# A change to a kernel

A Trainium2 kernel in raw Bass. Each change is traced through the code before it is run; then its result is given, and at the end why.

## The inputs

From the reference program:

~~~python
D_MODEL = 1024
BATCH = 1
SEQ = 512
DEPTH = 1
D_MIX = D_MODEL
GLA_WIDTH = D_MIX // 2
GLA_HEADS = 4
GLA_DV = GLA_WIDTH // GLA_HEADS
GLA_DK = GLA_DV // 2
GLA_KW = GLA_HEADS * GLA_DK
GLA_GATE_RANK = 16
GLA_TAU = 16.0
GLA_CHUNK = 64
ATT_WIDTH = D_MIX - GLA_WIDTH
ATT_HEADS = 8
ATT_HD = ATT_WIDTH // ATT_HEADS
ROT_DIM = ATT_HD // 4
ROPE_THETA = 500000.0
DILATED_PATTERNS = ((128, 1), (512, 4), (2048, 16))
ATT_BLOCK = 128
D_FF = 2816
EPS = 1e-6
IN_SIZES = (GLA_KW, GLA_KW, GLA_WIDTH, GLA_WIDTH, GLA_GATE_RANK, ATT_WIDTH, ATT_WIDTH, ATT_WIDTH)
D_IN = GLA_KW * 2 + GLA_WIDTH * 2 + GLA_GATE_RANK + ATT_WIDTH * 3
kernel_name = "hymba_gla_dilated_macaron_layer"
_drawn_inputs = setup_inputs
def setup_inputs(seed: int = 0) -> dict:
    key = jax.random.key(seed)
    ks = jax.random.split(key, 20)
    f32 = jnp.float32
    def nrm(k, shape, fan_in):
        return jax.random.normal(k, shape, f32) * (fan_in ** -0.5)
    def gain(k, shape):
        return 1.0 + 0.02 * jax.random.normal(k, shape, f32)
    x = jax.random.normal(ks[0], (BATCH, SEQ, D_MODEL), f32)
    positions = jnp.broadcast_to(jnp.arange(SEQ, dtype=jnp.int32)[None, :], (BATCH, SEQ))
    return {
        "x": x,
        "positions": positions,
        "ffn1_norm": gain(ks[1], (DEPTH, D_MODEL)),
        "ffn1_w1": nrm(ks[2], (DEPTH, D_MODEL, D_FF), D_MODEL),
        "ffn1_w3": nrm(ks[3], (DEPTH, D_MODEL, D_FF), D_MODEL),
        "ffn1_w2": nrm(ks[4], (DEPTH, D_FF, D_MODEL), D_FF),
        "mix_norm": gain(ks[5], (DEPTH, D_MODEL)),
        "w_in": nrm(ks[6], (DEPTH, D_MODEL, D_IN), D_MODEL),
        "gla_w_a2": nrm(ks[7], (DEPTH, GLA_GATE_RANK, GLA_KW), GLA_GATE_RANK),
        "gla_b_a": 0.01 * jax.random.normal(ks[8], (DEPTH, GLA_KW), f32),
        "gla_out_norm": gain(ks[9], (DEPTH, GLA_WIDTH)),
        "att_out_norm": gain(ks[10], (DEPTH, ATT_WIDTH)),
        "w_out": nrm(ks[11], (DEPTH, D_MIX, D_MODEL), D_MIX),
        "ffn2_norm": gain(ks[12], (DEPTH, D_MODEL)),
        "ffn2_w1": nrm(ks[13], (DEPTH, D_MODEL, D_FF), D_MODEL),
        "ffn2_w3": nrm(ks[14], (DEPTH, D_MODEL, D_FF), D_MODEL),
        "ffn2_w2": nrm(ks[15], (DEPTH, D_FF, D_MODEL), D_FF),
        "final_norm": gain(ks[16], (D_MODEL,)),
    }
def setup_inputs(seed=0):
    import zlib
    import numpy as np
    out = dict(_drawn_inputs(seed))
    spreads = {}
    factors = {'ffn1_norm': 4.655,
     'gla_b_a': 25.91,
     'gla_out_norm': 156.916,
     'att_out_norm': 87.273,
     'ffn2_norm': 25.359,
     'final_norm': 23.348}
    for name, (base, spread) in spreads.items():
        noise = np.random.default_rng([zlib.crc32(name.encode()), seed]).standard_normal(out[name].shape)
        drawn = base * np.exp(spread * noise) if base else spread * noise
        out[name] = __import__('jax').numpy.asarray(drawn.astype(out[name].dtype))
    for name, factor in factors.items():
        out[name] = (out[name] * factor).astype(out[name].dtype)
    return out
~~~

## The kernel

This version passes the check below. Parts that the changes do not touch are left out, as marked.

~~~python
import math
from contextlib import ExitStack
import numpy as np
import concourse.bass as bass
from concourse import mybir
F32 = mybir.dt.float32
F32R = mybir.dt.float32r
I32 = mybir.dt.int32
U32 = mybir.dt.uint32
ALU = mybir.AluOpType
ACT = mybir.ActivationFunctionType
P = 128
D = 1024
S = 512
KC = D // P
ST = S // P
# ... lines 17 to 19 left out
GLA_W, GLA_H, GLA_DV, GLA_DK, GLA_KW, GLA_RANK, CHUNK = 512, 4, 128, 64, 256, 16, 64
ATT_W, ATT_H, HD, ROT = 512, 8, 64, 16
NCH = S // CHUNK
EPS = 1e-6
# ... lines 24 to 26 left out
T_GQ, T_GK, T_GR, T_AQ, T_AK, T_GA = 0, 2, 4, 8, 9, 16
UP_W, A_W, V_W = 2 * D, 2 * D, 4 * S
# ... lines 29 to 32 left out
BANK_CREDIT = 4
WARM = 3
G_FFN1, G_MIX, G_FFN2, G_FINAL, G_GLA, G_ATT, G_BA = 0, 8, 16, 24, 32, 36, 40
N_GAINS = 42
C_ID, C_ONE, C_STRIP, C_TRI, C_SCAN, C_FREQ, C_SGN, C_EPS = 0, 128, 256, 768, 1280, 1792, 1793, 1794
N_CONST = 1795
# ... lines 39 to 47 stand in the diff
FAR = -1e30
def layer_program(nc, xT_in, positions, gains_in, up1, down1, w_proj, w_ga, w_v, w_a2, w_o, up2, down2,
                  const_in, outT):
    ctx = ExitStack()
    with ctx:
        def sb(name, shape, dt=F32, scope=ctx):
            return scope.enter_context(nc.sbuf_tensor(name, shape, dt))
        def sem(name):
            return ctx.enter_context(nc.semaphore(name))
# ... lines 57 to 64 left out
        projT = sb("projT", [P, 17, S], F32, mix_low)
# ... lines 66 to 71 left out
        cat_lo = sb("cat_lo", [P, GLA_H, S], F32R, cat_low)
        sb("over_cat_lo", [P, 17 - T_GR - GLA_H, S], F32, cat_low)
        cat_hi = sb("cat_hi", [P, GLA_H, S], F32R, cat_low)
# ... lines 75 to 77 left out
        h_hi = sb("h_hi", [P, KC, S], F32R)
        h_lo = sb("h_lo", [P, KC, S], F32R)
        w_hi = [sb(f"w_hi{j}", [P, UP_W], F32R) for j in range(2)]
        w_lo = [sb(f"w_lo{j}", [P, UP_W], F32R) for j in range(2)]
        x = sb("x", [P, KC, S])
        raw = [sb(f"raw{j}", [P, UP_W]) for j in range(2)]
        const = sb("const", [P, N_CONST])
        gains = sb("gains", [P, N_GAINS, 1])
        credit = sb("credit", [P, 1])
        wa2 = sb("wa2", [GLA_RANK, GLA_KW])
        rstd = sb("rstd", [P, S])
        rstd_tok = sb("rstd_tok", [P, ST])
        nrm = sb("nrm", [P, 3, ST])
# ... lines 91 to 95 left out
        ident = const[:, C_ID:C_ID + P]
        ones = const[:, C_ONE:C_ONE + P]
# ... lines 98 to 104 left out
        ffn_mem = {1: ffn_memory(1)}
        mix = ExitStack()
        v_att = sb("v_att", [P, ST, ATT_W], F32, mix)
        gt.append([gt1_0, sb("gt1_1", [P, S], F32, mix)])
        gt.append([sb(f"gt2_{p}", [P, S], F32, mix) for p in range(2)])
        negm = sb("negm", [P, 4 * ATT_H], F32, mix)
        den = sb("den", [P, 4 * ATT_H], F32, mix)
        rden = sb("rden", [P, 4 * ATT_H], F32, mix)
# ... lines 113 to 121 stand in the diff
        state = [sb(f"state{p}", [P, NCH, GLA_DV], F32, late) for p in range(2)]
# ... lines 123 to 128 stand in the diff
        early = ExitStack()
        sb("under_ffn1", [P, 2 * S], F32, early)
        pos_i = sb("pos_i", [P, S], I32, early)
# ... lines 132 to 135 left out
        ps = [ctx.enter_context(nc.psum_tensor(f"bank{b}", [P, S], F32)) for b in range(8)]
# ... lines 137 to 148 left out
        w_split = sem("w_split")
        tile_done = sem("tile_done")
        tile_out = sem("tile_out")
        v_half = sem("v_half")
        h_free = sem("h_free")
        h_round = sem("h_round")
        h_ready = sem("h_ready")
# ... lines 156 to 159 left out
        root_done = sem("root_done")
# ... lines 161 to 179 left out
        s_masked = sem("s_masked")
        exp_done = sem("exp_done")
        rden_done = sem("rden_done")
# ... lines 183 to 189 stand in the diff
        tail_done = sem("tail_done")
        et_done = sem("et_done")
# ... lines 192 to 201 stand in the diff
        gla_ln = sem("gla_ln")
        gla_rstd = sem("gla_rstd")
        gla_half = sem("gla_half")
        norm_diag_done = sem("norm_diag_done")
        rstd_wide = sem("rstd_wide")
        ag_done = sem("ag_done")
        ag_out = sem("ag_out")
# ... lines 209 to 215 stand in the diff
        block = ctx.enter_context(nc.Block())
        first_squares = [sumsq, square, rstd, ffn_mem[1][2], ffn_mem[1][3], rope_s, part, turn]
        FIRST_COLS = ((0, 2 * P), (2 * P, D))
# ... lines 219 to 221 left out
        def ffn_phases(u0, t0):
# ... lines 223 to 225 left out
                u0, t0 = u0 + b - a, t0 + 2 * (b - a)
                out.append(("down", u0, t0, KC, a))
                u0, t0 = u0 + KC, t0 + KC
# ... lines 229 to 234 stand in the diff
                    for kind, u0, _, n, a in ffn_phases(base, 0):
                        if u0 <= u < u0 + n:
                            return UP_W if kind == "up" else P * next(b - c for c, b in PARTS if c == a)
            return D if u == U_MIX else UP_W
        @block.sync
        def _(sp):
            def load(u, i, src):
                if not (isinstance(i, int) and u + 2 * i < 2):
                    sp.wait_ge(w_split, u - 1 + 2 * i)
                sp.dma_start(raw[u % 2][:, 0:src.shape[-1]], src).then_inc(w_in[u % 2], 16)
            def phase(u0, n, source):
                peeled = u0 == 0
                if peeled:
                    for j, (lo, hi) in enumerate(FIRST_COLS):
                        sp.dma_start(raw[0][:, lo:hi], source(0)[:, lo:hi]).then_inc(w_first[j], 16)
# ... lines 250 to 308 left out
        def _(act):
# ... lines 310 to 312 left out
            def split_next(u, i, tiles):
                if isinstance(i, int):
                    u, i = u + 2 * i, 0
                if u + 2 < N_UNITS:
                    act.wait_ge(tile_done, tiles)
                    split(u + 2, i, unit_size(u + 2))
            def round_h(layer, m, col):
                nc.scalar.activation(h_hi[:, m, :], x[:, m, :], ACT.Copy,
                                     scale=gains[:, col + m, :]).then_inc(h_round, 1)
# ... lines 322 to 392 left out
            for p in range(2):
                act.wait_ge(z_done, p + 1)
                nc.scalar.activation(gt[0][p][:], ps[5 - p][:], ACT.Identity,
                                     bias=gains[:, G_BA + p, :]).then_inc(z_out, 1)
# ... lines 397 to 427 left out
            def move_tile(n, w):
                t = T + 17 + 2 * n + w
                act.wait_ge(tile_done, t + 1)
                act.wait_ge(tile_out, BANK_CREDIT + t)
                nc.scalar.activation(projT[:, T_AQ + 2 * n + w, :], ps[w][:], ACT.Copy).then_inc(tile_out, 1)
            def square_gla(g):
                act.wait_ge(og_done, g + 1)
                nc.scalar.activation(o_gla[g][:], ps[4 + g][:], ACT.Copy).then_inc(og_copied, 1)
                nc.scalar.activation(sq_gla[g], ps[4 + g][:], ACT.Square).then_inc(og_squared, 1)
            square_gla(0)
            square_gla(1)
            move_tile(0, 0)
# ... lines 440 to 451 stand in the diff
                for e in range(2):
                    q = 2 * s + e
                    strip = probs[s % PROB_BUFS][e][:, 0:P * (s % 4 + 1)]
                    act.wait_ge(s_masked, q + 1)
                    nc.scalar.activation(strip, strip, ACT.Exp, bias=negm[:, q:q + 1], scale=-1.0,
                                         accum_out=den[:, q:q + 1]).then_inc(exp_done, 1)
            def move_probsT(s):
                width = P * (s % 4 + 1)
                for e in range(2):
# ... lines 461 to 517 stand in the diff
            act.wait_ge(sums_out, 5)
            nc.scalar.activation(nrm[:, 1, :], nrm[:, 0, :], ACT.Sqrt).then_inc(root_done, 1)
# ... lines 520 to 523 left out
        def _(dve):
            def split(u, i, size):
                dve.wait_ge(w_round, u + 1 + 2 * i)
                nc.vector.tensor_tensor(w_lo[u % 2][:, 0:size], raw[u % 2][:, 0:size],
                                        w_hi[u % 2][:, 0:size].bitcast(F32), ALU.subtract).then_inc(w_split, 1)
            def split_next(u, i):
                if isinstance(i, int):
                    u, i = u + 2 * i, 0
                if u + 2 < N_UNITS:
                    split(u + 2, i, unit_size(u + 2))
            def low_h(count, m, col):
                dve.wait_ge(h_round, count + 1)
                nc.vector.scalar_tensor_tensor(h_lo[:, m, :], x[:, m, :], gains[:, col + m, :],
                                               h_hi[:, m, :].bitcast(F32), ALU.mult, ALU.subtract).then_inc(h_ready, 1)
# ... lines 538 to 546 left out
            def reciprocal_root(root, n, out):
                dve.wait_ge(root_done, root + 1)
                nc.vector.reciprocal(out, out).then_inc(rstd_done, 1)
                dve.wait_ge(rstd_done, n + 1)
            def ffn(layer, base, tbase, g_hi, g_lo, gate, prod, norm_diag, next_gain):
                gb = FT * (layer // 2)
                for kind, u0, t0, n, a in ffn_phases(base, tbase):
                    def up(i, j, split_before=False):
# ... lines 555 to 566 left out
                        nc.vector.tensor_tensor(g_lo[:, f, :], prod[:], g_hi[:, f, :].bitcast(F32),
                                                ALU.subtract).then_inc(g_ready, 1)
                        dve.wait_ge(g_ready, gb + a + f + 1)
                    def down(i, j):
                        m = 2 * i + j
                        dve.wait_ge(tile_done, t0 + m + 1)
                        nc.vector.scalar_tensor_tensor(x[:, m, :], ps[4 + j][:], 0.5, x[:, m, :],
                                                       ALU.mult, ALU.add).then_inc(tile_out, 1)
                        if a:
                            if layer == 0:
                                low_h(8 + m, m, next_gain)
                            if not (layer == 2 and isinstance(i, int) and m == KC - 1):
                                add_square(layer + 1, m)
                        split_next(u0 + j, i)
# ... lines 581 to 587 stand in the diff
                        up(0, 0, True)
                        up(0, 1)
# ... lines 590 to 594 left out
            nc.vector.memset(credit[:], 0.0).then_inc(tile_out, BANK_CREDIT)
            nc.vector.memset(rope_c[:], 0.0).then_inc(warm_zero, 1)
            for m in range(KC):
                if m < 2:
                    lo, hi = FIRST_COLS[m]
                    dve.wait_ge(first_round, m + 1)
                    nc.vector.tensor_tensor(w_lo[0][:, lo:hi], raw[0][:, lo:hi], w_hi[0][:, lo:hi].bitcast(F32),
                                            ALU.subtract).then_inc(first_split, 1)
# ... lines 603 to 615 left out
            def chain(ins):
                steps[0] += 1
                ins.then_inc(dve_step, 1)
                dve.wait_ge(dve_step, steps[0])
# ... lines 620 to 623 left out
            U, T = U_MIX, T_MIX
# ... lines 625 to 637 left out
            def rotate(n):
# ... lines 639 to 644 left out
                half = ROT // 2
# ... lines 646 to 650 left out
            def rotated(n):
                t = T_AQ + n
                dve.wait_ge(rope_sin, n + 1)
                dve.wait_ge(rope_cos, n + 1)
                nc.vector.tensor_tensor(projT[:, t, :], projT[:, t, :], (square, sumsq)[n % 2][:],
                                        ALU.add).then_inc(rope_done, 1)
# ... lines 657 to 661 left out
            def mask_scores(s):
                width = P * (s % 4 + 1)
                for e in range(2):
                    q = 2 * s + e
                    dve.wait_ge(s_done, q + 1)
                    if s >= PROB_BUFS:
                        dve.wait_ge(pt_done, q - 2 * PROB_BUFS + 1)
                    nc.vector.tensor_tensor_reduce(out=probs[s % PROB_BUFS][e][:, 0:width], in0=ps[4 + e][:, 0:width],
# ... lines 670 to 686 stand in the diff
                nc.vector.tensor_tensor_scan(gt[1][p][:], const[:, C_SCAN:C_SCAN + S], gt[0][p][:], 0.0,
                                             ALU.mult, ALU.add).then_inc(b_done, 1)
            def gla_decay(p):
# ... lines 690 to 693 left out
                nc.vector.tensor_tensor(square[:].rearrange("p (c t) -> p c t", t=CHUNK),
                                        b[:, :, CHUNK - 1:CHUNK].broadcast_to([P, NCH, CHUNK]), b,
                                        ALU.subtract).then_inc(tail_done, 1)
            def gla_scale(p):
                dve.wait_ge(et_done, p + 1)
                nc.vector.tensor_tensor(gt[1][p][:], projT[:, T_GK + p, :], gt[1][p][:], ALU.mult).then_inc(gla_ready, 1)
                nc.vector.tensor_tensor(projT[:, T_GK + p, :], projT[:, T_GK + p, :], gt[2][p][:],
                                        ALU.mult).then_inc(gla_ready, 1)
# ... lines 702 to 707 left out
            def gla_states():
                dve.wait_ge(u_done, 2 * (NCH - 1))
                for c in range(NCH - 1):
                    for p in range(2):
                        u = ps[4 + 2 * p + c % 2][:, (c // 2) * P:(c // 2 + 1) * P]
                        if c == 0:
                            ins = nc.vector.tensor_copy(state[p][:, 1, :], u)
                        else:
                            dve.wait_ge(state_done, 2 * c + p - 1)
                            ins = nc.vector.scalar_tensor_tensor(
                                state[p][:, c + 1, :], state[p][:, c, :],
                                gt[0][p][:, c * CHUNK + CHUNK - 1:c * CHUNK + CHUNK], u, ALU.mult, ALU.add)
                        ins.then_inc(state_done, 1)
            def gla_head_norm(g):
                o = o_gla[g][:]
                dve.wait_ge(gla_rstd, g + 1)
                dve.wait_ge(og_copied, g + 1)
                nc.vector.tensor_tensor(o, o, sq_gla[g], ALU.mult).then_inc(gla_half, 1)
            def gla_gated_output(g):
                o = o_gla[g][:]
                dve.wait_ge(gla_half, g + 1)
                dve.wait_ge(gr_done, 4)
                nc.vector.scalar_tensor_tensor(o, o, gains[:, G_GLA + g, :], projT[:, T_GR + g, :],
# ... lines 731 to 738 stand in the diff
                chain(nc.vector.scalar_tensor_tensor(z, z, -0.5, v, ALU.mult, ALU.mult))
                chain(nc.vector.scalar_tensor_tensor(y, z, 1.5, y, ALU.add, ALU.mult))
            def narrow_norm(n, k, bank, width, diags):
                v, y = nrm[:, 0, :], nrm[:, 1, :]
                mean_square(n, ps[bank][:, 0:ST], width, v)
                reciprocal_root(k, n, y)
                refined_root()
# ... lines 746 to 764 stand in the diff
            project(1, T_GQ, T + 1)
            split_next(U + 1, 0)
            project(2, T_GK, T + 3)
            split_next(U + 2, 0)
# ... lines 769 to 777 left out
            nc.vector.scalar_tensor_tensor(rope_s[:], rope_s[:], const[:, C_SGN:C_SGN + 1], rstd[:],
                                           ALU.mult, ALU.mult).then_inc(rope_scaled, 1)
            nc.vector.tensor_tensor(rope_c[:], rope_c[:], rstd[:], ALU.mult).then_inc(rope_scaled, 1)
# ... lines 781 to 786 left out
            split_next(U + 5, 0)
            values_out(v_gla, (4, 5, 6, 7), T + 9)
            gla_scores_out(2, 0)
            gla_scores_out(3, 1)
            split_next(U + 6, 0)
            split_next(U + 7, 0)
            gla_states()
# ... lines 794 to 834 stand in the diff
            narrow_norm(4, 5, 7, D, ffn_mem[2][4])
            dve.wait_ge(rstd_wide, 1)
            for m in range(KC):
                nc.vector.scalar_tensor_tensor(x[:, m, :], x[:, m, :], gains[:, G_FINAL + m, :], ps[6][:],
                                               ALU.mult, ALU.mult).then_inc(fin_done, 1)
        @block.tensor
        def _(pe):
            def product(out, a_hi, a_lo, b_hi, b_lo, first, last):
                nc.tensor.matmul(out, a_hi, b_hi, start=first, stop=False)
                nc.tensor.matmul(out, a_hi, b_lo, start=False, stop=False)
                return nc.tensor.matmul(out, a_lo, b_hi, start=False, stop=last)
            def tile_of(slot, w, bank, order=range(KC), wait=None, base=0, hidden_g=None):
                m_hi, m_lo = hidden_g or (h_hi, h_lo)
                for pos, k in enumerate(order):
                    if wait is not None:
                        pe.wait_ge(wait, base + pos + 1)
                    col = (w * KC + k) * P if hidden_g is None else k * P
                    last = product(ps[bank][:], w_hi[slot][:, col:col + P], w_lo[slot][:, col:col + P],
                                   m_hi[:, k, :], m_lo[:, k, :], pos == 0, pos == len(order) - 1)
                last.then_inc(tile_done, 1)
            def channel_sums(n, bank, squares):
                nc.tensor.matmul(ps[bank][:], ones, squares, start=True, stop=True).then_inc(sums_done, 1)
            def ffn(layer, base, tbase, g_hi, g_lo, gate, prod, norm_diag):
                gb = FT * (layer // 2)
                for kind, u0, t0, n, a in ffn_phases(base, tbase):
                    def up(i, j, first=False):
                        pe.wait_ge(w_split, u0 + j + 1 + 2 * i)
                        for w in range(2):
# ... lines 863 to 869 stand in the diff
                                channel_sums(NORM[layer], 6, sumsq[:])
                    def first_unit():
                        for pos in range(KC + 1):
                            if pos < KC:
                                pe.wait_ge(first_round, min(pos // 2 + 1, 2))
                                pe.wait_ge(h_round, pos + 1)
                                nc.tensor.matmul(ps[0][:], w_hi[0][:, pos * P:pos * P + P], h_hi[:, pos, :],
                                                 start=pos == 0, stop=False)
                            if pos:
                                k = pos - 1
                                pe.wait_ge(first_split, min(k // 2 + 1, 2))
                                pe.wait_ge(h_ready, k + 1)
# ... lines 882 to 888 left out
                    def late_low(slot, w, bank, rounded, split):
                        rounded()
                        for k in range(KC):
                            col = (w * KC + k) * P
# ... lines 893 to 897 left out
                        for k in range(KC):
                            col = (w * KC + k) * P
# ... lines 900 to 999 left out
            def project_heads(n, w, half):
# ... lines 1001 to 1003 left out
                slot = (U + 9 + n) % 2
                for c in range(4 * half, 4 * half + 4):
                    col = (w * KC + c) * P
# ... lines 1007 to 1019 left out
            pe.wait_ge(tile_out, BANK_CREDIT + T + 9)
# ... lines 1021 to 1028 left out
            pe.wait_ge(gla_ready, 6)
            pe.wait_ge(ktail_out, 2)
            gla_scores(1, (0, 1))
# ... lines 1032 to 1042 stand in the diff
                    pe.wait_ge(rope_done, 2 * p + 2)
                if s:
                    pe.wait_ge(s_masked, 2 * s)
# ... lines 1046 to 1049 left out
                for c in range(pieces):
                    keys = slice(c * width, (c + 1) * width)
                    for e in range(2):
                        r = HD * e
                        last = nc.tensor.matmul(ps[4 + e][:, keys], projT[r:r + HD, T_AQ + 2 * p, i * P:(i + 1) * P],
                                                projT[r:r + HD, T_AK + 2 * p, keys], start=True, stop=True)
                        if c == pieces - 1:
                            last.then_inc(s_done, 1)
# ... lines 1058 to 1064 stand in the diff
                        pe.wait_ge(tile_out, BANK_CREDIT + T + 17)
                    for j in range(s % 4 + 1):
                        last = nc.tensor.transpose(ps[2 + e][:, j * P:(j + 1) * P],
                                                   probs[s % PROB_BUFS][e][:, j * P:(j + 1) * P], ident)
                    last.then_inc(pt_done, 1)
            def weigh_values(s):
# ... lines 1071 to 1154 stand in the diff
            for t in range(ST):
                tok = slice(t * P, (t + 1) * P)
# ... lines 1157 to 1163 stand in the diff
    c[:, C_ID:C_ID + P] = np.eye(P)
    c[:, C_ONE:C_ONE + P] = 1.0
    dist = (S - P + row)[:, None] - np.arange(S)[None, :]
# ... lines 1167 to 1169 left out
    c[:, C_TRI:C_TRI + S] = np.tile(tri, (1, ST))
# ... lines 1171 to 1180 left out
def kernel(x, positions, ffn1_norm, ffn1_w1, ffn1_w3, ffn1_w2, mix_norm, w_in, gla_w_a2, gla_b_a, gla_out_norm,
# ... lines 1182 to 1184 left out
    def col(v):
# ... lines 1186 to 1190 left out
    def pairs(b):
# ... lines 1192 to 1223 left out
~~~

## The check

Each version is built for the chip and then run in the instruction-level simulator with its race detector on. The run must end, and the outputs must be finite and agree with the reference within bounds. A version can fail by a data race, a semaphore race, a deadlock, NaN or inf, wrong values, a read of memory that it has not written, or a refusal by the build. The simulator fills memory that was never written with NaN and refuses most reads of bytes that still belong to an earlier tile. The race detector takes semaphore waits and drains, with what follows from them, as order. Queue order serves between TensorE's matmuls and transposes, except in the row-tile case below; on another engine it does not order a compute instruction's write after an earlier compute instruction's read, whatever the distance. It also counts as data races, when nothing orders them, two engines on one PSUM bank and 32-partition quadrant, reads included; two matmuls from different row tiles of one tiling mode into one bank and quadrant; and two Pool instructions in which different Q7 cores both read or both write the same 16 partitions, the cores being counted from each operand's start partition. A wait on an engine's compute instruction covers its earlier compute instructions. Most reads of SBUF or PSUM bytes last written under another tensor's name are refused, padding included.

## Change 1, to the kernel above

~~~diff
--- before.py
+++ after.py
@@ -39,9 +39,8 @@
 ATT_STEPS = 4 * ATT_H // 2
 PROB_BUFS = 3
 NORM = {0: 0, 2: 3}
-ROOT = {0: 0, 2: 4}
-OUT_BANKS = (0, 1, 6, 4)
-TURN_BANKS = (2, 3, 5, 7)
+GLA_BANKS = (0, 1, 4, 5)
+ATT_BANKS = (6, 2, 3, 7)
 MAGIC = 1.5 * 2.0 ** 23
 TWO_PI = (6.28125, 0.00193500518798828125, 2 * math.pi - 6.28125 - 0.00193500518798828125)
 SCORE_SCALE = HD ** -0.5
@@ -113,9 +112,8 @@
         late = ExitStack()
         probs = [[sb(f"probs{j}_{e}", [P, S], F32, late) for e in range(2)] for j in range(PROB_BUFS)]
         probsT = [[sb(f"probsT{j}_{e}", [P, S], F32, late) for e in range(2)] for j in range(2)]
-        o_tok = sb("o_tok", [P, ST, ATT_W], F32, late)
-        o_sq = sb("o_sq", [P, ST, 4], F32, late)
-        o_junk = sb("o_junk", [P, ST, P], F32, late)
+        o_hi = sb("o_hi", [P, 2, S], F32R, late)
+        o_lo = sb("o_lo", [P, 2, S], F32R, late)
         late.close()
         late = ExitStack()
         k_tok = [sb(f"k_tok{p}", [P, ST, P], F32, late) for p in range(2)]
@@ -123,6 +121,8 @@
         att_g = [sb(f"att_g{g}", [P, S], F32, late) for g in range(GLA_H)]
         late.close()
         mix.close()
+        sq_att = [projT[:, T_GQ + p, :] for p in range(4)]
+        out_part = [projT[:, T_AQ + j, :] for j in range(2)]
         o_gla = [gt[1][0], gt[1][1], gt[2][0], gt[2][1]]
         sq_gla = [projT[:, T_GK, :], projT[:, T_GK + 1, :], gt[0][0][:], gt[0][1][:]]
         ffn_mem[2] = ffn_memory(2)
@@ -183,7 +183,6 @@
         pt_done = sem("pt_done")
         pt_out = sem("pt_out")
         pv_done = sem("pv_done")
-        o_out = sem("o_out")
         dve_step = sem("dve_step")
         b_done = sem("b_done")
         eb_done = sem("eb_done")
@@ -192,10 +191,19 @@
         gla_ready = sem("gla_ready")
         ktail_done = sem("ktail_done")
         ktail_out = sem("ktail_out")
-        o_squared = sem("o_squared")
-        att_ms = sem("att_ms")
+        probs_scaled = sem("probs_scaled")
+        cat_round = sem("cat_round")
+        cat_ready = sem("cat_ready")
+        att_round = sem("att_round")
+        att_ready = sem("att_ready")
+        att_squared = sem("att_squared")
+        att_summed = sem("att_summed")
+        att_sums_done = sem("att_sums_done")
         att_ln = sem("att_ln")
-        att_turned = sem("att_turned")
+        att_rstd = sem("att_rstd")
+        gla_part_done = sem("gla_part_done")
+        gla_part_out = sem("gla_part_out")
+        att_part = sem("att_part")
         og_copied = sem("og_copied")
         og_squared = sem("og_squared")
         gla_sums_done = sem("gla_sums_done")
@@ -209,7 +217,6 @@
         u_done = sem("u_done")
         state_done = sem("state_done")
         og_done = sem("og_done")
-        att_scaled = sem("att_scaled")
         gla_scaled = sem("gla_scaled")
         fin_done = sem("fin_done")
         stored = sem("stored")
@@ -229,6 +236,8 @@
             return out
         def hidden(phase):
             return next(b - a for a, b in PARTS if a == phase[4])
+        def head_tiles(p):
+            return (o_hi[:, p, :], o_lo[:, p, :]) if p < 2 else (h_hi[:, 4 + p, :], h_lo[:, 4 + p, :])
         def unit_size(u):
             for base in (0, U_FFN2):
                 if base <= u < base + FFN_UNITS:
@@ -440,12 +449,11 @@
             move_tile(0, 1)
             square_gla(2)
             square_gla(3)
-            split_next(U + 9, 0, T + 19)
             for g in range(GLA_H):
                 act.wait_ge(gla_sums_done, g + 1)
                 nc.scalar.activation(sq_gla[g], ps[4 + g][:], ACT.Ln, bias=const[:, C_EPS:C_EPS + 1],
                                      scale=1.0 / GLA_DV).then_inc(gla_ln, 1)
-            for g in range(GLA_H):
+            def root_gla(g):
                 act.wait_ge(gla_ln, g + 1)
                 nc.scalar.activation(sq_gla[g], sq_gla[g], ACT.Exp, scale=-0.5).then_inc(gla_rstd, 1)
             def exp_scores(s):
@@ -461,57 +469,58 @@
                     q = 2 * s + e
                     act.wait_ge(pt_done, q + 1)
                     if s >= 2:
-                        act.wait_ge(pv_done, q - 3)
+                        act.wait_ge(pv_done, s - 1)
                     nc.scalar.activation(probsT[s % 2][e][:, 0:width], ps[2 + e][:, 0:width], ACT.Copy).then_inc(pt_out, 1)
-            def square_heads(p):
-                act.wait_ge(o_out, p + 1)
-                if p:
-                    act.wait_ge(o_squared, ST * p)
-                for t in range(ST):
-                    nc.scalar.activation(o_junk[:, t, :], o_tok[:, t, p * P:(p + 1) * P], ACT.Square,
-                                         accum_out=o_sq[:, t, p:p + 1]).then_inc(o_squared, 1)
             def high_concat(g):
                 act.wait_ge(gla_scaled, g + 1)
-                nc.scalar.activation(cat_hi[:, g, :], o_gla[g][:], ACT.Copy).then_inc(h_round, 1)
-            for k in range(ATT_STEPS + 1):
+                nc.scalar.activation(cat_hi[:, g, :], o_gla[g][:], ACT.Copy).then_inc(cat_round, 1)
+            def high_heads(p):
+                act.wait_ge(pv_done, 4 * p + 4)
+                nc.scalar.activation(head_tiles(p)[0], ps[6 + p % 2][:], ACT.Copy,
+                                     scale=gains[:, G_ATT + p, :]).then_inc(att_round, 1)
+                act.wait_ge(att_ready, p + 1)
+                nc.scalar.activation(sq_att[p], ps[6 + p % 2][:], ACT.Square).then_inc(att_squared, 1)
+            for k in range(ATT_STEPS + 2):
                 n, turn_of = k // 4 + 1, k % 4
                 if turn_of % 2 == 0 and n < 4:
                     move_tile(n, turn_of // 2)
                 if k < ATT_STEPS:
                     exp_scores(k)
-                if k:
-                    move_probsT(k - 1)
+                if k == 0:
+                    root_gla(0)
+                    root_gla(1)
+                    split_next(U + 9, 0, T + 19)
+                if k == 1:
+                    root_gla(2)
+                    root_gla(3)
+                if k >= 2:
+                    move_probsT(k - 2)
                 if turn_of == 2 and n < 4:
                     split_next(U + 9 + n, 0, T + 19 + 2 * n)
-                if 4 <= k <= 7:
-                    high_concat(k - 4)
-                if k >= 8 and turn_of == 0:
-                    square_heads(k // 4 - 2)
-            square_heads(3)
-            act.wait_ge(att_ms, 1)
-            nc.scalar.activation(nrm[:, 1, :], nrm[:, 0, :], ACT.Ln).then_inc(att_ln, 1)
+                if k in (2, 4, 6, 8):
+                    high_concat(k // 2 - 1)
+                if turn_of == 3 and k >= 7:
+                    high_heads(k // 4 - 1)
+            nc.scalar.activation(credit[:], ones[:, 0:1], ACT.Ln)
+            high_heads(3)
+            act.wait_ge(att_sums_done, 1)
+            nc.scalar.activation(rstd[:], ps[7][:], ACT.Ln, bias=const[:, C_EPS:C_EPS + 1],
+                                 scale=1.0 / ATT_W).then_inc(att_ln, 1)
             act.wait_ge(att_ln, 1)
-            nc.scalar.activation(nrm[:, 1, :], nrm[:, 1, :], ACT.Exp, scale=-0.5).then_inc(root_done, 1)
-            for k in range(4):
-                act.wait_ge(att_turned, k + 1)
-                nc.scalar.activation(h_hi[:, 4 + k, :], ps[TURN_BANKS[k]][:], ACT.Copy,
-                                     scale=gains[:, G_ATT + k, :]).then_inc(h_round, 1)
+            nc.scalar.activation(rstd[:], rstd[:], ACT.Exp, scale=-0.5).then_inc(att_rstd, 1)
             UO, TO = U + 13, T + 25
             for n in range(3):
                 split_next(UO + n, 0, TO + 2 * n + 2)
                 for m in (2 * n, 2 * n + 1):
                     act.wait_ge(tile_out, BANK_CREDIT + TO + m + 1)
-                    if m < 4:
-                        round_h(2, m, G_FFN2)
+                    round_h(2, m, G_FFN2)
                     square_x(2, m)
             act.wait_ge(tile_out, BANK_CREDIT + TO + 7)
             square_x(2, 6)
-            for m in range(4, KC):
-                if m < KC - 1:
-                    act.wait_ge(h_free, m - 3)
-                else:
-                    act.wait_ge(tile_out, BANK_CREDIT + TO + 8)
-                round_h(2, m, G_FFN2)
+            act.wait_ge(h_free, 1)
+            round_h(2, 6, G_FFN2)
+            act.wait_ge(tile_out, BANK_CREDIT + TO + 8)
+            round_h(2, 7, G_FFN2)
             square_x(2, 7)
             split_next(UO + 3, 0, TO + 8)
             ffn(2, U_FFN2, T_FFN2, ffn_mem[2][0], ffn_mem[2][2], ffn_mem[2][3], None)
@@ -581,7 +590,7 @@
                     step = up if kind == "up" else down
                     if kind == "up" and a == 0:
                         mean_square(NORM[layer], ps[6][:], D, rstd[:])
-                        reciprocal_root(ROOT[layer], NORM[layer], rstd[:])
+                        reciprocal_root(NORM[layer], NORM[layer], rstd[:])
                         clear_sums()
                     peeled = u0 == 0
                     if peeled:
@@ -670,17 +679,25 @@
                                                    in1=const[:, C_STRIP + S - width:C_STRIP + S],
                                                    scale=-SCORE_SCALE, scalar=3e38, op0=ALU.add, op1=ALU.min,
                                                    accum_out=negm[:, q:q + 1]).then_inc(s_masked, 1)
-            def weigh_heads(p):
-                pair = slice(8 * p, 8 * p + 8)
-                dve.wait_ge(exp_done, 8 * p + 8)
+            def scale_probs(s):
+                pair = slice(2 * s, 2 * s + 2)
+                dve.wait_ge(exp_done, 2 * s + 2)
                 nc.vector.reciprocal(rden[:, pair], den[:, pair]).then_inc(rden_done, 1)
-                dve.wait_ge(rden_done, p + 1)
-                dve.wait_ge(pv_done, 8 * p + 8)
-                nc.vector.tensor_tensor(
-                    o_tok[:, :, p * P:(p + 1) * P].rearrange("p t (e d) -> p t e d", d=HD),
-                    ps[6 + p % 2][:].rearrange("p (t e d) -> p t e d", e=2, d=HD),
-                    rden[:, pair].rearrange("p (t e d) -> p t e d", e=2, d=1).broadcast_to([P, ST, 2, HD]),
-                    ALU.mult).then_inc(o_out, 1)
+                dve.wait_ge(rden_done, s + 1)
+                for e in range(2):
+                    strip = probs[s % PROB_BUFS][e][:, 0:P * (s % 4 + 1)]
+                    nc.vector.tensor_scalar(strip, strip, rden[:, 2 * s + e:2 * s + e + 1], None,
+                                            ALU.mult).then_inc(probs_scaled, 1)
+            def low_heads(p):
+                dve.wait_ge(att_round, p + 1)
+                high, low = head_tiles(p)
+                nc.vector.scalar_tensor_tensor(low, ps[6 + p % 2][:], gains[:, G_ATT + p, :], high.bitcast(F32),
+                                               ALU.mult, ALU.subtract).then_inc(att_ready, 1)
+            def add_heads(p):
+                dve.wait_ge(att_squared, p + 1)
+                if p > 1:
+                    dve.wait_ge(att_summed, p - 1)
+                nc.vector.tensor_tensor(sq_att[0], sq_att[0], sq_att[p], ALU.add).then_inc(att_summed, 1)
             def gla_cumsum(p):
                 dve.wait_ge(log_done, p + 1)
                 chain(nc.vector.scalar_tensor_tensor(gt[0][p][:], gt[0][p][:], 0.0, gt[1][p][:], ALU.min, ALU.subtract))
@@ -731,8 +748,8 @@
                                                ALU.mult, ALU.mult).then_inc(gla_scaled, 1)
             def low_concat(g, low, tile, high):
                 dve.wait_ge(gla_scaled, g + 1)
-                dve.wait_ge(h_round, 16 + g + 1)
-                nc.vector.tensor_tensor(low, tile, high.bitcast(F32), ALU.subtract).then_inc(h_ready, 1)
+                dve.wait_ge(cat_round, g + 1)
+                nc.vector.tensor_tensor(low, tile, high.bitcast(F32), ALU.subtract).then_inc(cat_ready, 1)
             def refined_root():
                 v, y, z = nrm[:, 0, :], nrm[:, 1, :], nrm[:, 2, :]
                 chain(nc.vector.tensor_tensor(z, y, y, ALU.mult))
@@ -746,19 +763,6 @@
                 for t in range(ST):
                     last = nc.vector.tensor_scalar(diags[:, t, :], ident, y[:, t:t + 1], None, ALU.mult)
                     last.then_inc(norm_diag_done, 1)
-            def att_norm():
-                dve.wait_ge(o_squared, 4 * ST)
-                chain(nc.vector.tensor_reduce(nrm[:, 2, :], o_sq[:], mybir.AxisListType.X, ALU.add))
-                nc.vector.tensor_scalar(nrm[:, 0, :], nrm[:, 2, :], 1.0 / ATT_W, EPS, ALU.mult, ALU.add).then_inc(att_ms, 1)
-                dve.wait_ge(root_done, 4)
-                refined_root()
-                for t in range(ST):
-                    nc.vector.tensor_scalar(o_tok[:, t, :], o_tok[:, t, :], nrm[:, 1, t:t + 1], None,
-                                            ALU.mult).then_inc(att_scaled, 1)
-            def low_heads(k):
-                dve.wait_ge(h_round, 16 + 4 + k + 1)
-                nc.vector.scalar_tensor_tensor(h_lo[:, 4 + k, :], ps[TURN_BANKS[k]][:], gains[:, G_ATT + k, :],
-                                               h_hi[:, 4 + k, :].bitcast(F32), ALU.mult, ALU.subtract).then_inc(h_ready, 1)
             for g in range(GLA_H):
                 nc.vector.memset(att_g[g][:], 0.0).then_inc(dve_step, 1)
             steps[0] += GLA_H
@@ -794,41 +798,63 @@
             values_out(v_att, (2, 3, 0, 1), T + 13)
             split_next(U + 8, 0)
             rotate_pair(0)
-            split_next(U + 9, 0)
-            for k in range(ATT_STEPS):
+            for k in range(ATT_STEPS + 1):
                 n, turn_of = k // 4 + 1, k % 4
-                mask_scores(k)
-                if turn_of % 2 == 0 and n < 4:
+                rotates = turn_of % 2 == 0 and n < 4
+                if k < ATT_STEPS:
+                    mask_scores(k)
+                if rotates:
                     rotate(2 * n + turn_of // 2)
+                if k:
+                    scale_probs(k - 1)
+                if rotates:
+                    rotated(2 * n + turn_of // 2)
+                if k == 0:
+                    split_next(U + 9, 0)
                 if turn_of == 2 and n < 4:
                     split_next(U + 9 + n, 0)
-                if 1 <= k <= 4:
-                    gla_head_norm(k - 1)
-                    gla_gated_output(k - 1)
-                if 5 <= k <= 8:
-                    low_concat(k - 5, cat_lo[:, k - 5, :], o_gla[k - 5][:], cat_hi[:, k - 5, :])
-                if k >= 7 and turn_of == 3:
-                    weigh_heads(k // 4 - 1)
-                if turn_of % 2 == 0 and n < 4:
-                    rotated(2 * n + turn_of // 2)
-            weigh_heads(3)
-            att_norm()
-            for k in range(4):
-                low_heads(k)
+                if k % 2 and k < 8:
+                    gla_head_norm(k // 2)
+                    gla_gated_output(k // 2)
+                if k % 2 and 3 <= k <= 9:
+                    g = k // 2 - 1
+                    low_concat(g, cat_lo[:, g, :], o_gla[g][:], cat_hi[:, g, :])
+                if turn_of == 3 and k >= 7:
+                    low_heads(k // 4 - 1)
+                if turn_of == 0 and k >= 12:
+                    add_heads(k // 4 - 2)
+            def add_gla(m):
+                dve.wait_ge(gla_part_done, m + 1)
+                nc.vector.tensor_tensor(x[:, m, :], x[:, m, :], ps[GLA_BANKS[m % 4]][:], ALU.add).then_inc(gla_part_out, 1)
+            add_gla(0)
+            add_gla(1)
+            low_heads(3)
+            add_heads(3)
+            add_gla(2)
+            add_gla(3)
             clear_sums()
             UO, TO = U + 13, T + 25
             for m in range(KC):
-                if 1 <= m <= 4:
-                    low_h(24 + m - 1, m - 1, G_FFN2)
                 if m == KC - 1:
-                    for k in range(4, KC - 1):
-                        low_h(24 + k, k, G_FFN2)
+                    low_h(16 + 6, 6, G_FFN2)
+                if m >= 4:
+                    add_gla(m)
+                if m == 0:
+                    dve.wait_ge(att_rstd, 1)
                 dve.wait_ge(tile_done, TO + m + 1)
-                nc.vector.tensor_tensor(x[:, m, :], x[:, m, :], ps[OUT_BANKS[m % 4]][:], ALU.add).then_inc(tile_out, 1)
+                if m >= 2:
+                    dve.wait_ge(tile_out, BANK_CREDIT + TO + m - 1)
+                nc.vector.tensor_tensor(out_part[m % 2], ps[ATT_BANKS[m % 4]][:], rstd[:], ALU.mult).then_inc(att_part, 1)
+                dve.wait_ge(gla_part_out, m + 1)
+                dve.wait_ge(att_part, m + 1)
+                nc.vector.tensor_tensor(x[:, m, :], x[:, m, :], out_part[m % 2], ALU.add).then_inc(tile_out, 1)
                 if m == KC - 1:
-                    low_h(24 + m, m, G_FFN2)
+                    dve.wait_ge(tile_out, BANK_CREDIT + TO + KC)
+                    low_h(16 + m, m, G_FFN2)
                 if m % 2 and m < KC - 1:
                     split_next(UO + m // 2, 0)
+                if 1 <= m <= 6:
+                    low_h(16 + m - 1, m - 1, G_FFN2)
                 add_square(2, m)
             split_next(UO + 3, 0)
             ffn(2, U_FFN2, T_FFN2, *ffn_mem[2], None)
@@ -863,7 +889,7 @@
                             t = t0 + 4 * i + 2 * j + w
                             pe.wait_ge(tile_out, t + BANK_CREDIT - 3)
                             tile_of((u0 + j) % 2, w, 2 * j + w, wait=h_ready if first and w == 0 else None,
-                                    base=12 * layer)
+                                    base=8 * layer)
                             if first and w == 0 and layer:
                                 pe.wait_ge(sq_added, 9 * layer)
                                 pe.wait_ge(tile_out, BANK_CREDIT + t0)
@@ -1032,11 +1058,18 @@
             project_values(7, 0, (2, 3, 0, 1), lambda t: pe.wait_ge(ag_out, t + 1))
             gla_adds()
             project_values(8, 1, (2, 3, 0, 1), None)
+            def gla_sums(g):
+                pe.wait_ge(og_squared, g + 1)
+                nc.tensor.matmul(ps[4 + g][:], ones, sq_gla[g], start=True, stop=True).then_inc(gla_sums_done, 1)
             gla_output(0)
             project(9, T + 17, T + 16)
             gla_output(1)
+            gla_sums(0)
+            gla_sums(1)
             project_heads(1, 0, 0)
             project_heads(1, 0, 1)
+            gla_sums(2)
+            gla_sums(3)
             def scores(s):
                 p, i = s // 4, s % 4
                 if i == 0:
@@ -1058,7 +1091,7 @@
             def transpose_probs(s):
                 for e in range(2):
                     q = 2 * s + e
-                    pe.wait_ge(exp_done, q + 1)
+                    pe.wait_ge(probs_scaled, q + 1)
                     if s:
                         pe.wait_ge(pt_out, q - 1)
                     else:
@@ -1071,84 +1104,85 @@
                 p, i = s // 4, s % 4
                 if i == 0:
                     if p >= 2:
-                        pe.wait_ge(o_out, p - 1)
+                        pe.wait_ge(att_ready, p - 1)
+                        pe.wait_ge(att_squared, p - 1)
                     else:
                         pe.wait_ge(gla_ln, 4)
-                for e in range(2):
-                    h = 2 * p + e
-                    pe.wait_ge(pt_out, 2 * s + e + 1)
-                    out = ps[6 + p % 2][:, (2 * i + e) * HD:(2 * i + e + 1) * HD]
-                    for j in range(i + 1):
-                        last = nc.tensor.matmul(out, probsT[s % 2][e][:, j * P:(j + 1) * P],
-                                                v_att[:, j, h * HD:(h + 1) * HD], start=j == 0, stop=j == i)
-                    last.then_inc(pv_done, 1)
+                pe.wait_ge(pt_out, 2 * s + 2)
+                for j in range(i + 1):
+                    for e in range(2):
+                        h = 2 * p + e
+                        last = nc.tensor.matmul(ps[6 + p % 2][HD * e:HD * (e + 1), i * P:(i + 1) * P],
+                                                v_att[:, j, h * HD:(h + 1) * HD], probsT[s % 2][e][:, j * P:(j + 1) * P],
+                                                start=j == 0, stop=j == i, skip_group_check=True)
+                last.then_inc(pv_done, 1)
             UO, TO = U + 13, T + 25
-            def chunk(m, k, hi, lo, first, last):
+            def chunk(m, k, bank, hi, lo, first, last):
                 w, slot = m % 2, (UO + m // 2) % 2
                 col = (w * KC + k) * P
-                return product(ps[OUT_BANKS[m % 4]][:], w_hi[slot][:, col:col + P], w_lo[slot][:, col:col + P],
-                               hi, lo, first, last)
-            def out_first_half(m, half):
+                return product(ps[bank][:], w_hi[slot][:, col:col + P], w_lo[slot][:, col:col + P], hi, lo, first, last)
+            def gla_part(m, half):
                 if half == 0:
                     pe.wait_ge(w_split, UO + m // 2 + 1)
                     if m < 2:
                         pe.wait_ge(tile_out, BANK_CREDIT + T + 23 + m + 1)
-                    elif m == 2:
-                        pe.wait_ge(o_out, 3)
+                    elif m < 4:
+                        pe.wait_ge(s_masked, 2 * ATT_STEPS + m - 3)
                     else:
-                        pe.wait_ge(s_masked, 2 * ATT_STEPS - 1)
+                        pe.wait_ge(gla_part_out, m - 3)
                 for k in (2 * half, 2 * half + 1):
                     if m == 0:
-                        pe.wait_ge(h_ready, 16 + k + 1)
-                    chunk(m, k, cat_hi[:, k, :], cat_lo[:, k, :], k == 0, False)
-            def out_rest(m, chunks):
-                for k in chunks:
+                        pe.wait_ge(cat_ready, k + 1)
+                    ins = chunk(m, k, GLA_BANKS[m % 4], cat_hi[:, k, :], cat_lo[:, k, :], k == 0, k == 3)
+                if half:
+                    ins.then_inc(gla_part_done, 1)
+            def heads_part(m, pairs):
+                if m >= 4 and pairs[0] == 0:
+                    pe.wait_ge(att_part, m - 3)
+                for p in pairs:
                     if m == 0:
-                        pe.wait_ge(h_ready, 16 + k + 1)
-                    hi, lo = (cat_hi[:, k, :], cat_lo[:, k, :]) if k < 4 else (h_hi[:, k, :], h_lo[:, k, :])
-                    ins = chunk(m, k, hi, lo, k == 0, k == KC - 1)
-                    if m == KC - 1 and 4 <= k < KC - 1:
+                        pe.wait_ge(att_ready, p + 1)
+                    hi, lo = head_tiles(p)
+                    ins = chunk(m, 4 + p, ATT_BANKS[m % 4], hi, lo, p == 0, p == 3)
+                    if m == KC - 1 and p == 2:
                         ins.then_inc(h_free, 1)
-                ins.then_inc(tile_done, 1)
-            for g in range(GLA_H):
-                pe.wait_ge(og_squared, g + 1)
-                nc.tensor.matmul(ps[4 + g][:], ones, sq_gla[g], start=True, stop=True).then_inc(gla_sums_done, 1)
-            for k in range(ATT_STEPS + 2):
+                if pairs[-1] == 3:
+                    ins.then_inc(tile_done, 1)
+            for k in range(ATT_STEPS + 3):
                 if k < ATT_STEPS:
                     scores(k)
                 if k < 10:
                     n, part_of = (k + 2) // 4 + 1, (k + 2) % 4
                     project_heads(n, part_of // 2, part_of % 2)
                 if 10 <= k <= 12:
-                    out_first_half((k - 10) // 2, (k - 10) % 2)
-                if 1 <= k <= ATT_STEPS:
-                    transpose_probs(k - 1)
-                if k >= 2:
-                    weigh_values(k - 2)
-            def spread(n, bank, diags):
-                pe.wait_ge(norm_diag_done, ST * (n + 1))
-                for t in range(ST):
-                    last = nc.tensor.matmul(ps[bank][:, t * P:(t + 1) * P], ones, diags[:, t, :], start=True, stop=True)
-                last.then_inc(rstd_wide, 1)
-            out_first_half(1, 1)
-            for m in (2, 3):
-                out_first_half(m, 0)
-                out_first_half(m, 1)
+                    gla_part((k - 10) // 2, (k - 10) % 2)
+                if k == ATT_STEPS:
+                    gla_part(1, 1)
+                    gla_part(2, 0)
+                if k == ATT_STEPS + 1:
+                    gla_part(2, 1)
+                    gla_part(3, 0)
+                if k == ATT_STEPS + 2:
+                    gla_part(3, 1)
+                if 2 <= k < ATT_STEPS + 2:
+                    transpose_probs(k - 2)
+                if k >= 3:
+                    weigh_values(k - 3)
+            pe.wait_ge(att_squared, 3)
+            heads_part(0, (0, 1, 2))
+            heads_part(0, (3,))
+            pe.wait_ge(att_squared, 4)
+            pe.wait_ge(att_summed, 3)
+            nc.tensor.matmul(ps[7][:], ones, sq_att[0], start=True, stop=True).then_inc(att_sums_done, 1)
             pe.wait_ge(pt_out, 2 * ATT_STEPS)
-            pe.wait_ge(s_masked, 2 * ATT_STEPS)
-            pe.wait_ge(o_out, 4)
-            for t in range(ST):
-                pe.wait_ge(att_scaled, t + 1)
-                for k in range(4):
-                    last = nc.tensor.transpose(ps[TURN_BANKS[k]][:, t * P:(t + 1) * P], o_tok[:, t, k * P:(k + 1) * P], ident)
-                    if t == ST - 1:
-                        last.then_inc(att_turned, 1)
-            for m in range(4):
-                out_rest(m, range(4, KC))
+            heads_part(1, range(4))
+            heads_part(2, range(4))
+            pe.wait_ge(att_ln, 1)
+            heads_part(3, range(4))
             for m in range(4, KC):
-                pe.wait_ge(w_split, UO + m // 2 + 1)
-                pe.wait_ge(tile_out, BANK_CREDIT + TO + m - 3)
-                out_rest(m, range(KC))
+                gla_part(m, 0)
+                gla_part(m, 1)
+                heads_part(m, range(4))
             ffn(2, U_FFN2, T_FFN2, *ffn_mem[2])
             pe.wait_ge(sq_added, 9 * 2 + KC)
             pe.wait_ge(sq_done, 8 * 3)
@@ -1157,7 +1191,10 @@
                 nc.tensor.matmul(ps[7][:, t:t + 1], sumsq[:, tok], ones[:, 0:1], start=True, stop=False)
                 last = nc.tensor.matmul(ps[7][:, t:t + 1], square[:, tok], ones[:, 0:1], start=False, stop=True)
             last.then_inc(sums_done, 1)
-            spread(0, 6, ffn_mem[2][4])
+            pe.wait_ge(norm_diag_done, ST)
+            for t in range(ST):
+                last = nc.tensor.matmul(ps[6][:, t * P:(t + 1) * P], ones, ffn_mem[2][4][:, t, :], start=True, stop=True)
+            last.then_inc(rstd_wide, 1)
 def _constants():
     c = np.zeros((P, N_CONST), np.float32)
     row = np.arange(P)
~~~

### Trace

**1. The diff, in order.**
- Constants: `ROOT`, `OUT_BANKS`, `TURN_BANKS` go; `GLA_BANKS = (0,1,4,5)` and `ATT_BANKS = (6,2,3,7)` come.
- SBUF: `o_tok`, `o_sq`, `o_junk` become `o_hi`, `o_lo`. New views are `sq_att` (projT 0..3) and `out_part` (projT 8, 9).
- Semaphores: `o_out`, `o_squared`, `att_ms`, `att_turned`, `att_scaled` go; `cat_*`, `att_*`, `gla_part_*`, `probs_scaled` come.
- `head_tiles` picks `o_hi/o_lo` for p<2, `h_hi/h_lo[6,7]` otherwise.
- ACT: `high_heads` replaces `square_heads`, probsT moves lag by two steps, and the attention root uses `rstd` and `att_rstd`, with no `root_done`.
- DVE: `reciprocal_root(NORM[layer], ...)`, `scale_probs`, `low_heads`, `add_heads`; `att_norm` is removed; the output adds are split in two.
- PE: FFN base is `8 * layer`, `gla_sums` moves earlier, values give transposed heads directly, output is split into `gla_part` and `heads_part`, and `spread` is inlined.

**2. Space.** The first `late` layout was 12288 + 8192 + 8192 + 64 + 2048 = 30784 bytes per partition. It is now 12288 + 8192 + 4096 + 4096 = 28672. It shrinks.

**3. Softmax pipeline.** `exp_scores(s)` fills `den`; `scale_probs(s)` waits `exp_done, 2*s + 2`, takes reciprocals, waits `rden_done`, then scales both strips. Transposes wait `probs_scaled, q + 1`. Is there a cycle at k=3? DVE `mask_scores(3)` waits for `pt_done` of step 0, which PE issues at k=2. At k=2 PE needs scale 0, done by DVE at k=1. ACT `move_probsT(s)` at k=s+2 waits `pv_done, s - 1`, meaning weigh(s-2), issued at PE iteration s+1. At the end, k=17 moves step 15 and PE k=18 weighs it. No cycle.

**4. Value matmuls.** Output is `ps[6 + p % 2][HD*e:HD*(e+1), i*P:(i+1)*P]`, so e=0 writes quadrants 0, 1 and e=1 writes 2, 3. Does the interleaving of e clear bits? The Trainium skill's PSUM page makes the zero region the bank times the quadrants written, so the two groups are independent. For one e, group i ends before group i+1 starts, and a later start clears bits, not data. Values are v^T times probs^T, the right orientation. Both contract all 128 rows.

**5. Head banks.** ACT copies bank 6+p%2 after `pv_done, 4*p+4`; DVE reads it after `att_round`; ACT squares after `att_ready`. Weigh p=2 waits `att_ready, 1` and `att_squared, 1`. PE `heads_part(0)` into bank 6 waits `att_squared, 3`; the sums into bank 7 wait `att_squared, 4`. Bank 7 is reused by `heads_part(3)` after `att_ln, 1`. Banks 2 and 3 wait for all 32 `pt_out`. These close.

**6. Squares and scale.** `sq_att[2]` and `[3]` share bytes with `sq_gla[0]` and `[1]`. DVE reads those at k=1 and 3; ACT writes at k=15 and after, following `att_ready, 3` and `4`, which come later in DVE. `add_heads` 1, 2, 3 gives `att_summed` 3, the value PE awaits. The normalisation is per token, the free axis, so multiplying the projection by `rstd` afterwards is algebraically the same; Ln has scale 1/512 and the eps bias, then Exp with -0.5.

**7. Concatenation.** `gla_gated_output(g)` runs at k=1,3,5,7; `high_concat` at k=2,4,6,8; `low_concat` at k=3,5,7,9 after `cat_round, g + 1`. PE waits `cat_ready, k + 1`. All four counts match.

**8. Output tiles.** `gla_part` m=0,1 wait the final projection moves; m=2,3 wait `s_masked` 31 and 32 for banks 4 and 5; m=4..7 wait `gla_part_out` 1..4. `heads_part` m=4..7 wait `att_part` 1..4. `out_part[m % 2]` is rewritten after `tile_out` of m-2. At m=7 DVE first does `low_h(22, 6)`: ACT needs `h_free, 1`, which PE gives in `heads_part(7)` at p=2. PE there needs `gla_part_out` 4 and `att_part` 4, both past. No cycle. Round and ready counts are 16 before FFN2, so `8 * layer` gives 16; cat counts moved off these semaphores.

**9. FFN2 bank reuse.** The first tile waits for output m=4's `tile_out`; `add_gla(4)` has then left bank 0. The next ones wait m=5, 6, 7, covering banks 1, 2, 3. Channel sums in bank 6 wait all eight. This closes.

**10. `root_done`, after the ACT increment was removed.** Each norm goes sums, mean square, ACT Sqrt, reciprocal. The old attention path also did `...ACT.Exp, scale=-0.5).then_inc(root_done, 1)`, with DVE waiting `root_done, 4`. Old numbering: norms 0, 1, 2 gave 1, 2, 3; attention gave 4; FFN2 (`ROOT[2] = 4`) waited for 5; the final norm waited for 6.

The new attention path increments `att_rstd`. FFN2 was renumbered: `NORM[2] = 3`, so it waits for 4, the increment it now gets. Was the final norm renumbered too? The unchanged call is `narrow_norm(4, 5, 7, D, ffn_mem[2][4])`; its signature is `(n, k, bank, width, diags)` and its body has `reciprocal_root(k, n, y)`. That runs `dve.wait_ge(root_done, root + 1)` with root=5, a wait for 6.

The increments available are norms 0, 1, 2, then FFN2 as 4, then ACT's last Sqrt after `sums_out, 5` as 5. Some earlier ACT sites are in omitted lines, but the old waits 4, 5, 6 and `sums_out, 5` for five norms fix the count. The diff adds no other `root_done` increment. The value stops at 5.

**11. Consequence.** DVE never passes that wait. `norm_diag_done` is not incremented, PE waits at `norm_diag_done, ST`, `rstd_wide` never comes and `fin_done` stays 0. Nothing downstream can supply a sixth root.

**12. Remaining places.** The added `Ln` into `credit` reads `ones`, loaded long before; the printed lines show no reader of its result. `rstd` is overwritten by ACT after the sums chain, which follows the DVE rope reads.

**13. Weighing.** The pipeline, banks and aliases show no race in the printed lines. The stale root index is met on every schedule: the last norm waits for 6 with only 5 increments. The forecast is a hang in the final normalisation.

Verdict before the run: it deadlocks (chance of passing: 3 in 100).

### Result

The version deadlocked.

~~~text
DeadlockException: Deadlock detected!
simulate(): machine quiescent with 33 timeline(s) still parked — deadlock:
  core 0 I-1407: parked on SemWait { wait: SyncWait { sync_type: semaphore, id: 193, ant_name: Some("fin_done"), wait_mode: sem_ge_imm, wait_value: Some(2), wait_reg: None }, receive_overhead_ns: 4 }
  core 0 I-2673: parked on SemWait { wait: SyncWait { sync_type: semaphore, id: 132, ant_name: Some("root_done"), wait_mode: sem_ge_imm, wait_value: Some(6), wait_reg: None }, receive_overhead_ns: 7 }
  core 0 I-398: parked on SemWait { wait: SyncWait { sync_type: semaphore, id: 193, ant_name: Some("fin_done"), wait_mode: sem_ge_imm, wait_value: Some(1), wait_reg: None }, receive_overhead_ns: 0 }
[cut]
~~~

## Trying a fix

Step 10 found it: I-2673 is parked on `root_done` for 6, the `root + 1` of `narrow_norm(4, 5, 7, D, ffn_mem[2][4])`, while only 5 increments remain; the `fin_done` waits for 1 and 2 follow, as step 11 says. The repair must pass root 4; the increments themselves are right.

~~~diff
--- before.py
+++ after.py
@@ -859,5 +859,5 @@
             split_next(UO + 3, 0)
             ffn(2, U_FFN2, T_FFN2, *ffn_mem[2], None)
-            narrow_norm(4, 5, 7, D, ffn_mem[2][4])
+            narrow_norm(4, 4, 7, D, ffn_mem[2][4])
             dve.wait_ge(rstd_wide, 1)
             for m in range(KC):
~~~

The last norm now waits for `root_done` 5, which the Sqrt after `sums_out, 5` gives, so the reciprocal, the diagonals and the final stores can follow. The argument `k` serves only that wait, so no value changes. The simulator already ran to this point with no race reported. What remains untested is the final norm itself, whose lines are otherwise unchanged, and the numerical comparison, which depends on the new attention normalisation. Chance of passing: 85 in 100.

The patched version passed the check.

The run confirms that one number was the fault: with root index 4 the last norm completes and the outputs agree in the simulator; the patched version was not run on a chip. The patch cures the fault and gives up nothing of the change. The forecast calls the final norm's lines "otherwise unchanged", but change 1 replaced `spread(0, 6, ffn_mem[2][4])` by inlined lines that do the same. The count of 5 rests partly on left-out lines.

## Why change 1 failed

A wait for at least a count needs increments that add up to that count to be reachable. The rule follows from the code and the message; the Trainium skill's page on debugging hangs lists unsatisfiable semaphore waits as a cause of kernel hangs, so a chip would hang too (not run). Before the change, the attention path's own increment of `root_done` kept `ROOT[2]` and the index in the final call one ahead of the norm numbers; `ROOT[0]`, which comes before it, equalled its norm number.

The trace in hindsight. The forecast of a deadlock was right, and step 10 decided it; steps 11 and 13 drew the right consequence. Step 10 rested partly on left-out ACT lines and rebuilt their count from the old waits 4, 5 and 6 and from `sums_out, 5`; the message and the pass of the patched version bear it out.

To carry over. When a change adds or removes an increment of a shared counting semaphore, or moves one to another semaphore, recount every later wait on each semaphore touched, including indices passed as plain numbers through helpers in calls that the diff does not touch.
